# A change to a kernel

A Trainium2 kernel in Tile. Each change is traced through the code before it is run; then its result is given, and at the end why.

## The inputs

From the reference program:

~~~python
D_MODEL = 2048
BATCH = 1
SEQ = 512
DEPTH = 1
PLE_DIM = 256
HG_HEADS = 8
HG_DK = 128
HG_DV = 128
HG_WIDTH = HG_HEADS * HG_DK
HG_CHUNK = 64
MLA_HEADS = 8
MLA_NOPE = 128
MLA_ROPE = 64
MLA_V = 128
MLA_Q_LORA = 512
MLA_KV_LORA = 512
MLA_QK = MLA_NOPE + MLA_ROPE
ROPE_THETA = 10000.0
ATTN_BLOCK = 128
PEER_HEADS = 8
PEER_NKEYS = 128
PEER_N = PEER_NKEYS * PEER_NKEYS
PEER_QDIM = 256
PEER_TOPK = 16
PEER_BLOCK = 128
IN_SIZES = (HG_WIDTH, HG_WIDTH, HG_WIDTH, HG_WIDTH,
            MLA_Q_LORA, MLA_KV_LORA, MLA_ROPE, D_MODEL, D_MODEL)
IN_WIDTH = 4 * HG_WIDTH + MLA_Q_LORA + MLA_KV_LORA + MLA_ROPE + 2 * D_MODEL
NORM_EPS = 1e-6
MASK_VALUE = -1e30
kernel_name = "hybrid_hgrn2_mla_peer_block"
_drawn_inputs = setup_inputs
def setup_inputs(seed: int = 0) -> dict:
    key = jax.random.key(seed)
    ks = jax.random.split(key, 24)
    f32 = jnp.float32
    def nrm(k, shape, scale):
        return jax.random.normal(k, shape, f32) * scale
    def gain(k, shape):
        return 1.0 + 0.05 * jax.random.normal(k, shape, f32)
    L, D = DEPTH, D_MODEL
    return {
        "x": nrm(ks[0], (BATCH, SEQ, D), 1.0),
        "p": nrm(ks[1], (DEPTH, BATCH, SEQ, PLE_DIM), 1.0),
        "positions": jnp.broadcast_to(jnp.arange(SEQ, dtype=jnp.int32), (BATCH, SEQ)),
        "norm_mix": gain(ks[2], (L, D)),
        "w_in": nrm(ks[3], (L, D, IN_WIDTH), D ** -0.5),
        "lb_logits": nrm(ks[4], (DEPTH + 1, HG_WIDTH), 0.5),
        "hg_norm": gain(ks[5], (L, HG_WIDTH)),
        "mla_q_norm": gain(ks[6], (L, MLA_Q_LORA)),
        "mla_kv_norm": gain(ks[7], (L, MLA_KV_LORA)),
        "w_uq": nrm(ks[8], (L, MLA_Q_LORA, MLA_HEADS * MLA_QK), MLA_Q_LORA ** -0.5),
        "w_ukv": nrm(ks[9], (L, MLA_KV_LORA, MLA_HEADS * (MLA_NOPE + MLA_V)), MLA_KV_LORA ** -0.5),
        "w_a": nrm(ks[10], (L, HG_WIDTH, D), HG_WIDTH ** -0.5),
        "w_b": nrm(ks[11], (L, MLA_HEADS * MLA_V, D), (MLA_HEADS * MLA_V) ** -0.5),
        "w_o": nrm(ks[12], (L, D, D), D ** -0.5),
        "norm_ffn": gain(ks[13], (L, D)),
        "peer_wq": nrm(ks[14], (L, D, PEER_HEADS * PEER_QDIM), D ** -0.5),
        "peer_k1": nrm(ks[15], (L, PEER_NKEYS, PEER_QDIM // 2), (PEER_QDIM // 2) ** -0.5),
        "peer_k2": nrm(ks[16], (L, PEER_NKEYS, PEER_QDIM // 2), (PEER_QDIM // 2) ** -0.5),
        "peer_u": nrm(ks[17], (L, PEER_N, D), D ** -0.5),
        "peer_v": nrm(ks[18], (L, PEER_N, D), PEER_HEADS ** -0.5),
        "norm_ple": gain(ks[19], (L, D)),
        "w_pg": nrm(ks[20], (L, D, D), D ** -0.5),
        "w_pe": nrm(ks[21], (L, PLE_DIM, D), PLE_DIM ** -0.5),
        "norm_final": gain(ks[22], (D,)),
    }
def setup_inputs(seed=0):
    import zlib
    import numpy as np
    out = dict(_drawn_inputs(seed))
    spreads = {}
    factors = {'mla_q_norm': 5.445,
     'mla_kv_norm': 4.662,
     'norm_ple': 95.568,
     'hg_norm': 6.267,
     'norm_ffn': 3.33}
    for name, (base, spread) in spreads.items():
        noise = np.random.default_rng([zlib.crc32(name.encode()), seed]).standard_normal(out[name].shape)
        drawn = base * np.exp(spread * noise) if base else spread * noise
        out[name] = __import__('jax').numpy.asarray(drawn.astype(out[name].dtype))
    for name, factor in factors.items():
        out[name] = (out[name] * factor).astype(out[name].dtype)
    return out
~~~

## The kernel

This version passes the check below. Parts that the changes do not touch are left out, as marked.

~~~python
import math
from contextlib import ExitStack
import numpy as np
import concourse.bass as bass
import concourse.tile as tile
from concourse import mybir
from concourse._compat import with_exitstack
F32 = mybir.dt.float32
F32R = mybir.dt.float32r
U32 = mybir.dt.uint32
I32 = mybir.dt.int32
AF = mybir.ActivationFunctionType
OP = mybir.AluOpType
AX = mybir.AxisListType
PSUM = bass.MemoryType.PSUM
DRAM = bass.MemoryType.DRAM
T = 512
D = 2048
KT = 16
NA = 128
NB = T - NA
NJ = 8
RAW, SPLIT = 4, 4
TC = 32
EPS = 1e-6
NEG = -1e30
TWO_PI = 2.0 * math.pi
def _pieces(value, count, bits):
    out, rest = [], value
    for _ in range(count - 1):
        m, e = math.frexp(rest)
        p = math.ldexp(math.floor(m * 2 ** bits), e - bits)
        out.append(p)
        rest -= p
    out.append(float(np.float32(rest)))
    return out
@with_exitstack
def kernel_body(ctx: ExitStack, tc: tile.TileContext, a, dbg=None):
    nc = tc.nc
    dbg = dbg or {}
    V, S, G, TE = nc.vector, nc.scalar, nc.gpsimd, nc.tensor
    def flat(t):
        return t.rearrange("p a b -> p (a b)")
    const = ctx.enter_context(tc.tile_pool(name="const", bufs=1, side="left"))
    ws = ctx.enter_context(tc.tile_pool(name="ws", bufs=1, side="left"))
    tmp = ctx.enter_context(tc.tile_pool(name="tmp", bufs=2, side="left"))
    psA = ctx.enter_context(tc.tile_pool(name="psA", bufs=4, space=PSUM))
    psB = ctx.enter_context(tc.tile_pool(name="psB", bufs=4, space=PSUM))
    dram = ctx.enter_context(tc.tile_pool(name="dram", bufs=1, space=DRAM))
    def acc():
        return psA.tile([128, 512], F32, name="acc")
    def mx():
        return psB.tile([128, 512], F32, name="mx")
    def t2(name="t2", bufs=6):
        return tmp.tile([128, 512], F32, name="t2", bufs=bufs)
    class Ring:
        def __init__(self, pool, n, shape, dt, name):
            self.tiles = [pool.tile(shape, dt, name=f"{name}{i}") for i in range(n)]
            self.at = 0
        def __call__(self):
            t = self.tiles[self.at % len(self.tiles)]
            self.at += 1
            return t
    raws = Ring(ws, RAW, [128, 1024], F32, "raw")
    his = Ring(ws, SPLIT, [128, 1024], F32R, "hi")
    los = Ring(ws, SPLIT, [128, 1024], F32R, "lo")
    class Stream:
        def __init__(self, src, now=True):
            self.raw, self.parts = [], []
            for h in range(2):
                raw = raws()
                nc.sync.dma_start(raw, src[:, h * 1024:(h + 1) * 1024])
                self.raw.append(raw)
            if now:
                self.split()
        def split(self):
            for raw in self.raw:
                hi, lo = his(), los()
                S.activation(hi, raw, AF.Copy)
                V.tensor_tensor(lo, raw, hi.bitcast(F32), op=OP.subtract)
                self.parts.append((hi, lo))
        def part(self, i, n):
            w = 2048 // n
            h, o = divmod(i * w, 1024)
            hi, lo = self.parts[h]
            return hi[:, o:o + w], lo[:, o:o + w]
    class Ahead:
        def __init__(self, srcs):
            self.srcs = list(srcs)
            self.loaded, self.ready = [], []
            self.load()
            self.load()
            self.split()
        def load(self):
            if self.srcs:
                self.loaded.append(Stream(self.srcs.pop(0), now=False))
        def split(self):
            if self.loaded:
                w = self.loaded.pop(0)
                w.split()
                self.ready.append(w)
        def step(self):
            self.load()
            self.split()
            return self.ready.pop(0)
    def mm3(out, lh, ll, rh, rl, start, stop):
        TE.matmul(out, lhsT=lh, rhs=rh, start=start, stop=False)
        TE.matmul(out, lhsT=lh, rhs=rl, start=False, stop=False)
        TE.matmul(out, lhsT=ll, rhs=rh, start=False, stop=stop)
    def split(hi, lo, src, gain=None):
        if gain is None:
            S.activation(hi, src, AF.Copy)
            V.tensor_tensor(lo, src, hi.bitcast(F32), op=OP.subtract)
        else:
            S.activation(hi, src, AF.Copy, scale=gain)
            V.scalar_tensor_tensor(lo, src, gain, hi.bitcast(F32), op0=OP.mult, op1=OP.subtract)
    def cols_proj(src, xh, xl, kt=KT):
        w = Stream(src)
        ps = acc()
        for k in range(kt):
            mm3(ps, *w.part(k, kt), xh[:, k], xl[:, k], k == 0, k == kt - 1)
        return ps
    def rows_proj(srcs, blocks, before=None):
        ps = [acc() for _ in blocks]
# ... lines 125 to 136 left out
    def rstd_cols(ss, n, name):
        nb = ss.shape[-1]
        rc = tmp.tile([128, 4], F32, name=name, bufs=1)[:, :nb]
        m = tmp.tile([128, 4], F32, name="rc_m", bufs=1)[:, :nb]
        t = tmp.tile([128, 4], F32, name="rc_t", bufs=1)[:, :nb]
        S.activation(rc, ss, AF.Sqrt, scale=1.0 / n, bias=eps)
        V.tensor_scalar(m, ss, 1.0 / n, EPS, op0=OP.mult, op1=OP.add)
        V.reciprocal(rc, rc)
        V.tensor_tensor(t, m, rc, op=OP.mult)
        V.tensor_tensor(t, t, rc, op=OP.mult)
        V.tensor_scalar(t, t, -0.5, 1.5, op0=OP.mult, op1=OP.add)
        V.tensor_tensor(rc, rc, t, op=OP.mult)
        return rc
    def sums_over_features(sq):
        ps = mx()
        for b in range(4):
            TE.matmul(ps[:, b:b + 1], lhsT=sq[:, b * 128:(b + 1) * 128], rhs=ones[:, :1],
                      start=True, stop=True)
        return ps[:, :4]
    def rows_of(rc, out):
        nb = rc.shape[-1]
        dg = t2()[:, :nb * 128]
        for b in range(nb):
            V.tensor_scalar(dg[:, b * 128:(b + 1) * 128], ident, rc[:, b:b + 1], None, op0=OP.mult)
        ps = mx()[:, :nb * 128]
        TE.matmul(ps, lhsT=ones, rhs=dg, start=True, stop=True)
        S.activation(out, ps, AF.Copy)
        return out
    class SumSq:
        def __init__(self, acc=None):
            self.acc = tmp.tile([128, T], F32, name="sqacc", bufs=1) if acc is None else acc
            self.n = 0
        def add(self, x):
            if self.n == 0:
                S.activation(self.acc, x, AF.Square)
            else:
                s = t2()
                S.activation(s, x, AF.Square)
                V.tensor_tensor(self.acc, self.acc, s, op=OP.add)
            self.n += 1
    def dump(name, src):
        if name in dbg:
            nc.sync.dma_start(dbg[name], src)
    cst = const.tile([128, 770], F32, name="cst")
    nc.gpsimd.dma_start(cst, a["consts"])
    CM, M3, negmask = cst[:, 0:256], cst[:, 256:384], cst[:, 384:512]
    ident, iota, freq, sgn = cst[:, 512:640], cst[:, 640:768], cst[:, 768:769], cst[:, 769:770]
    tril = const.tile([128, 128], U32, name="tril")
    gains = const.tile([128, 80], F32, name="gains")
# ... lines 186 to 188 left out
    ones = const.tile([128, 128], F32, name="ones")
    V.memset(ones, 1.0)
    eps = const.tile([128, 1], F32, name="eps")
    V.memset(eps, EPS)
    V.tensor_copy(tril, CM[:, 128:256])
    ga_s = [dram.tile([128, T], F32, name=f"ga{i}") for i in range(16)]
    gb_s = [dram.tile([128, T], F32, name=f"gb{i}") for i in range(16)]
    oa_s = [dram.tile([128, T], F32, name=f"oa{i}") for i in range(8)]
    ob_s = [dram.tile([128, T], F32, name=f"ob{i}") for i in range(8)]
    x1_s = [dram.tile([128, T], F32, name=f"x1s{i}") for i in range(16)]
    sc_s = [dram.tile([128, 2048], F32, name=f"sc{i}") for i in range(4)]
    pe_s = [dram.tile([128, T], F32, name=f"pe{i}") for i in range(16)]
    z_s = dram.tile([128 // NJ, 128, NJ, NB], F32, name="z_s")
    G_s = dram.tile([NB // TC, 128, 128 * TC], F32, name="G_s")
    xpool = tc.alloc_tile_pool(name="xpool", bufs=1, side="right")
    xh = xpool.tile([128, KT, T], F32R, name="xh")
    xl = xpool.tile([128, KT, T], F32R, name="xl")
    def x_chunk(k):
        r = t2()
        nc.sync.dma_start(r, a["xT"][k])
        split(xh[:, k], xl[:, k], r, g_mix[:, k:k + 1])
    xblocks = [(xh[:, :, b * 128:(b + 1) * 128], xl[:, :, b * 128:(b + 1) * 128]) for b in range(4)]
    hg = tc.alloc_tile_pool(name="hg", bufs=1, side="left")
    ss = tmp.tile([128, 4], F32, name="ss", bufs=1)
    ss2 = tmp.tile([128, 2, 4], F32, name="ss2", bufs=1)
    def x_stats():
        for b in range(4):
            for h in range(2):
                xr = raws()
                nc.sync.dma_start(xr, a["x"][b * 128:(b + 1) * 128, h * 1024:(h + 1) * 1024])
                S.activation(xr, xr, AF.Square, accum_out=ss2[:, h, b:b + 1])
        V.tensor_tensor(ss, ss2[:, 0], ss2[:, 1], op=OP.add)
        rc = rstd_cols(ss, D, "rc_mix")
        rr = const.tile([128, T], F32, name="rr_mix")
        rows_of(rc, rr)
        return rc, rr
    def lower_bound(cs):
        lbt = hg.tile([128, 2, 512], F32, name="lbt")
# ... lines 227 to 234 left out
        V.tensor_tensor(e1, e0, e1, op=OP.add)
# ... lines 236 to 240 left out
    for i in range(2):
        t = hg.tile([128, 4, 128], F32, name=f"abuf{i}")
# ... lines 243 to 245 left out
    for hh in range(2):
# ... lines 247 to 252 left out
        g_t = hg.tile([128, 4, 512], F32, name="g_t")
        k_t = hg.tile([128, 4, 512], F32, name="k_t")
        v_t = hg.tile([128, 4, 512], F32, name="v_t")
        qT = hg.tile([128, 4, T], F32, name="qT")
        ogT = hg.tile([128, 4, T], F32, name="ogT")
# ... lines 258 to 265 left out
        for b in range(4):
            S.activation(v_t[:, b], ps_i[b], AF.Copy, scale=rc_mix[:, b:b + 1])
        for c in range(4):
            ps = cols_proj(a["w_q"][hh * 4 + c], xh, xl)
# ... lines 270 to 280 left out
        for h in range(4):
            hs = slice(h * 128, (h + 1) * 128)
            kT_ps = mx()
            for b in range(4):
                TE.transpose(kT_ps[:, b * 128:(b + 1) * 128], k_t[:, b, hs], ident)
            kT = hg.tile([128, T], F32, name="kT", bufs=4)
            S.activation(kT, kT_ps, AF.Copy)
            kTs.append(kT)
        for b in range(4):
            dps = mx()
            TE.matmul(dps, lhsT=M3, rhs=g_t[:, b], start=True, stop=True)
            e4 = t2()
            S.activation(e4, dps, AF.Exp)
            V.tensor_tensor(k_t[:, b], k_t[:, b], e4, op=OP.mult)
        for h in range(4):
            head = hh * 4 + h
            hs = slice(h * 128, (h + 1) * 128)
            e1 = hg.tile([128, 4, 128], F32, name="e1", bufs=2)
            e3 = hg.tile([128, 4, 128], F32, name="e3", bufs=1)
            qe = hg.tile([128, T], F32, name="qe", bufs=1)
            e2 = hg.tile([128, 4, 128], F32, name="e2", bufs=2)
            for bb in range(2):
                bps = mx().rearrange("p (b m t) -> p b m t", b=2, m=2)
                for b in range(2):
                    TE.matmul(bps[:, b], lhsT=g_t[:, bb * 2 + b, hs], rhs=CM, start=True, stop=True)
                o = slice(bb * 2, bb * 2 + 2)
                S.activation(e1[:, o], bps[:, :, 0], AF.Exp)
                S.activation(e2[:, o], bps[:, :, 0], AF.Exp, scale=-1.0)
                S.activation(e3[:, o], bps[:, :, 1], AF.Exp)
            qin, kin, eb = flat(e1), flat(e2), flat(e3)
            V.tensor_tensor(qin, qin, qT[:, h], op=OP.mult)
            V.tensor_tensor(kin, kin, kTs[h], op=OP.mult)
            V.tensor_tensor(qe, eb, qT[:, h], op=OP.mult)
            A_ps = mx()
            for b in range(4):
                bs = slice(b * 128, (b + 1) * 128)
                TE.matmul(A_ps[:, bs], lhsT=kin[:, bs], rhs=qin[:, bs], start=True, stop=True)
            ab = abuf[head % 2]
            for b in range(4):
                V.copy_predicated(ab[:, b], tril, A_ps[:, b * 128:(b + 1) * 128])
            states = [None]
            for n in range(7):
                dS = psB.tile([128, 512], F32, name="mx")
                r = slice((n % 2) * 64, (n % 2) * 64 + 64)
                TE.matmul(dS[:, :128], lhsT=k_t[r, n // 2, hs], rhs=v_t[r, n // 2, hs],
                          start=True, stop=True)
                st = hg.tile([128, 128], F32, name="st", bufs=10)
                if n == 0:
                    S.activation(st, dS[:, :128], AF.Copy)
                else:
                    V.scalar_tensor_tensor(st, states[-1], eb[:, n * 64 + 63:n * 64 + 64], dS[:, :128],
                                           op0=OP.mult, op1=OP.add)
                states.append(st)
            o_ps = mx()
            for b in range(4):
                bs = slice(b * 128, (b + 1) * 128)
                TE.matmul(o_ps[:, bs], lhsT=v_t[:, b, hs], rhs=ab[:, b], start=True, stop=False,
                          skip_group_check=True)
                for n in (2 * b, 2 * b + 1):
                    if n:
                        ns = slice(n * 64, n * 64 + 64)
                        TE.matmul(o_ps[:, ns], lhsT=states[n], rhs=qe[:, ns], start=False,
                                  stop=n == 2 * b + 1, skip_group_check=True)
            sq = t2()
            S.activation(sq, o_ps, AF.Square)
            ms = mx()
            TE.matmul(ms, lhsT=ones, rhs=sq, start=True, stop=True)
            S.activation(sq, ms, AF.Ln, scale=1.0 / 128, bias=eps)
            S.activation(sq, sq, AF.Exp, scale=-0.5)
            V.scalar_tensor_tensor(sq, o_ps, g_hg[:, head:head + 1], sq, op0=OP.mult, op1=OP.mult)
            V.tensor_tensor(sq, sq, ogT[:, h], op=OP.mult)
            nc.sync.dma_start(oa_s[head], sq)
            dump(f"oa{head}", sq)
    hg.release()
    def gate_proj(src, dst):
        ps = cols_proj(src, xh, xl)
        t = t2()
        V.tensor_tensor(t, ps, rr_mix, op=OP.mult)
        nc.sync.dma_start(dst, t)
    ml = tc.alloc_tile_pool(name="ml", bufs=1, side="left")
    lat = {}
    for name, src, gain in (("q", "w_mq", g_q), ("kv", "w_mkv", g_kv)):
        ch = ml.tile([128, 4, T], F32R, name=f"ch_{name}")
        cl = ml.tile([128, 4, T], F32R, name=f"cl_{name}")
        sq = SumSq()
        for c in range(4):
# ... lines 367 to 369 left out
            sq.add(t)
            split(ch[:, c], cl[:, c], t, gain[:, c:c + 1])
        rc = rstd_cols(sums_over_features(sq.acc), 512, f"rc_{name}")
        rr = ml.tile([128, T], F32, name=f"rr_{name}")
        rows_of(rc, rr)
        lat[name] = (ch, cl, rc, rr)
    cosT = ml.tile([128, T], F32, name="cosT")
    sinT = ml.tile([128, T], F32, name="sinT")
    pos_i = tmp.tile([128, T], I32, name="t2", bufs=6)
# ... lines 379 to 381 left out
    V.tensor_scalar(ang, ang, freq, None, op0=OP.mult)
# ... lines 383 to 388 left out
    S.activation(w, ang, AF.Sin, scale=0.5)
    V.tensor_tensor(w, w, w, op=OP.mult)
    V.tensor_scalar(cosT, w, -2.0, 1.0, op0=OP.mult, op1=OP.add)
    V.tensor_scalar(sinT, sinT, sgn, None, op0=OP.mult)
    dump("cosT", cosT)
    dump("sinT", sinT)
    krope = ml.tile([128, T], F32, name="krope")
    ps = cols_proj(a["w_kr"][0], xh, xl)
# ... lines 397 to 399 left out
    V.tensor_tensor(t, ps, t, op=OP.mult)
# ... lines 401 to 404 left out
    qh, ql, _, rr_q = lat["q"]
    vh, vl, rc_kv, rr_kv = lat["kv"]
    qscale = 1.0 / math.sqrt(192.0)
    V.tensor_scalar(rr_q, rr_q, qscale, None, op0=OP.mult)
    V.tensor_tensor(cosT, cosT, rr_q, op=OP.mult)
    V.tensor_tensor(sinT, sinT, rr_q, op=OP.mult)
    vblocks = [(vh[:, :, b * 128:(b + 1) * 128], vl[:, :, b * 128:(b + 1) * 128]) for b in range(4)]
    for hp in range(4):
        w = Stream(a["w_uq"][hp])
        def lat_cols(c, rh, rl):
            ps = acc()
            s = slice(c * 128, c * 128 + 128)
            for k in range(4):
                hi, lo = w.part(k, 4)
                mm3(ps, hi[:, s], lo[:, s], rh[:, k], rl[:, k], k == 0, k == 3)
            return ps
        qn = ml.tile([128, 2, T], F32, name="qn", bufs=2)
        qr = ml.tile([128, T], F32, name="qr", bufs=2)
        kn = ml.tile([128, 2, T], F32, name="kn", bufs=2)
        vv = ml.tile([128, 4, 256], F32, name="vv", bufs=2)
        for c in range(2):
            V.tensor_tensor(qn[:, c], lat_cols(c, qh, ql), rr_q, op=OP.mult)
        V.tensor_tensor(qr, lat_cols(2, qh, ql), cosT, op=OP.mult)
        t = t2()
        V.tensor_tensor(t, lat_cols(3, qh, ql), sinT, op=OP.mult)
        V.tensor_tensor(qr, qr, t, op=OP.add)
# ... lines 431 to 446 left out
        for c in range(2):
# ... lines 448 to 450 left out
            for qb in range(4):
# ... lines 452 to 457 left out
                st = tmp.tile([128, 4], F32, name="sm", bufs=4)
# ... lines 459 to 483 left out
    opool = tc.alloc_tile_pool(name="opool", bufs=1, side="right")
    ypool = tc.alloc_tile_pool(name="ypool", bufs=1, side="left")
    oh = opool.tile([128, 16, T], F32R, name="oh")
    ol = opool.tile([128, 16, T], F32R, name="ol")
# ... lines 488 to 491 left out
    yh = ypool.tile([128, 16, T], F32R, name="yh")
    yl = ypool.tile([128, 16, T], F32R, name="yl")
    for mt in range(0, 16, 2):
        ps = []
# ... lines 496 to 514 left out
    x1pool = tc.alloc_tile_pool(name="x1pool", bufs=1, side="right")
    x1 = x1pool.tile([128, 16, T], F32, name="x1")
    ph = x1pool.tile([128, 2, T], F32R, name="ph")
    pl = x1pool.tile([128, 2, T], F32R, name="pl")
    for k in range(2):
        r = t2()
        nc.sync.dma_start(r, a["pT"][k])
        split(ph[:, k], pl[:, k], r)
    sq = SumSq()
    for mt in range(16):
        r = t2()
        nc.sync.dma_start(r, a["xT"][mt])
        ps = cols_proj(a["w_o"][mt], yh, yl)
# ... lines 528 to 530 left out
        dump(f"x1{mt}", x1[:, mt])
    ypool.release()
    hpool = tc.alloc_tile_pool(name="hpool", bufs=1, side="left")
    hBh = hpool.tile([128, 16, NB], F32R, name="hBh")
    hBl = hpool.tile([128, 16, NB], F32R, name="hBl")
    hrow = hpool.tile([128, D], F32, name="hrow")
    hApool = tc.alloc_tile_pool(name="hApool", bufs=1, side="left")
    hAh = hApool.tile([128, 16, NA], F32R, name="hAh")
    hAl = hApool.tile([128, 16, NA], F32R, name="hAl")
    for m in range(16):
        if m % 8 == 0:
            w = Stream(a["w_pe"][m // 8])
        pe_ps = mx()
        for k in range(2):
            mm3(pe_ps, *w.part((m % 8) * 2 + k, 16), ph[:, k], pl[:, k], k == 0, k == 1)
        t = t2()
        S.activation(t, pe_ps, AF.Copy)
        nc.sync.dma_start(pe_s[m], t)
        if m == 3:
            rc = rstd_cols(sums_over_features(sq.acc), D, "rc_ffn")
        if m == 8:
            rr = rows_of(rc, x1pool.tile([128, T], F32, name="rr_ffn"))
    for c in range(4):
        hT_ps = mx()
        for k in range(4):
            kt = c * 4 + k
            t = t2()
            V.scalar_tensor_tensor(t, x1[:, kt], g_ffn[:, kt:kt + 1], rr, op0=OP.mult, op1=OP.mult)
            split(hAh[:, kt], hAl[:, kt], t[:, :NA])
            split(hBh[:, kt], hBl[:, kt], t[:, NA:])
            TE.transpose(hT_ps[:, k * 128:k * 128 + 128], t[:, :NA], ident)
        S.activation(hrow[:, c * 512:(c + 1) * 512], hT_ps, AF.Copy)
    dump("hrow", hrow)
    x1pool.release()
    gpool = tc.alloc_tile_pool(name="gpool", bufs=1, side="right")
    upool = tc.alloc_tile_pool(name="upool", bufs=1, side="right")
    kk_t = upool.tile([128, 2, 128], F32, name="kk_t")
    nc.scalar.dma_start(kk_t, a["kT"].rearrange("h c k -> c h k"))
    hblocks = [(hAh, hAl)] + [(hBh[:, :, b * 128:(b + 1) * 128], hBl[:, :, b * 128:(b + 1) * 128])
                              for b in range(3)]
    def topk16(val, idx, src, width):
        scr = upool.tile([128, 256], F32, name="scr", bufs=2)
        V.max(val[:, 0:8], src)
        V.max_index(idx[:, 0:8], val[:, 0:8], src)
        V.match_replace(scr[:, :width], val[:, 0:8], src, -3.0e38)
        V.max(val[:, 8:16], scr[:, :width])
        V.max_index(idx[:, 8:16], val[:, 8:16], scr[:, :width])
    scores_A = []
    def topk(b, i1o, i2o, gate):
        t = {}
        def start():
            t["scores"] = upool.tile([128, 16, 128], F32, name="scores")
            if b:
                nc.sync.dma_start(flat(t["scores"]), sc_s[b])
            else:
                scores_A.append(t["scores"])
            for n, shape, dt in (("val", [128, 16, 16], F32), ("idx", [128, 16, 16], U32),
                                 ("idf", [128, 16, 16], F32), ("cv", [128, 8, 16], F32),
                                 ("ci", [128, 8, 16], U32), ("cu", [128, 2, 8, 16], U32),
                                 ("cf", [128, 2, 8, 16], F32), ("sm8", [128, 8], F32)):
                t[n] = upool.tile(shape, dt, name=n)
        def halves(i):
            for k in range(i, i + 2):
                topk16(t["val"][:, k], t["idx"][:, k], t["scores"][:, k], 128)
        def cands(h):
            v4 = t["val"].rearrange("p (h s) k -> p h s k", s=2)
            cand = t2().rearrange("p (h x y) -> p h x y", h=2, x=16)
            for c in range(1):
                V.tensor_tensor(cand[:, c], v4[:, h + c, 0, :, None].to_broadcast([128, 16, 16]),
                                v4[:, h + c, 1, None, :].to_broadcast([128, 16, 16]), op=OP.add)
            for c in range(1):
                topk16(t["cv"][:, h + c], t["ci"][:, h + c], flat(cand[:, c]), 256)
        def decode():
            V.tensor_copy(flat(t["idf"]), flat(t["idx"]))
            V.tensor_scalar(t["cu"][:, 0], t["ci"], 4, None, op0=OP.logical_shift_right)
            V.tensor_scalar(t["cu"][:, 1], t["ci"], 15, None, op0=OP.bitwise_and)
            V.tensor_copy(t["cf"], t["cu"])
        def lookup(s, h0, out):
            i4 = t["idf"].rearrange("p (h s) k -> p h s k", s=2)
            for h in range(h0, h0 + 2):
                eq = t2().rearrange("p (x y) -> p x y", y=16)[:, :16]
                V.tensor_tensor(eq, t["cf"][:, s, h, :, None].to_broadcast([128, 16, 16]),
                                iota[:, None, :16].to_broadcast([128, 16, 16]), op=OP.is_equal)
                V.tensor_tensor(eq, eq, i4[:, h, s, None, :].to_broadcast([128, 16, 16]), op=OP.mult)
                V.tensor_reduce(out[:, h * 16:h * 16 + 16], eq, axis=AX.X, op=OP.add)
        def gates():
            cv = t["cv"]
            g3 = gate.rearrange("p (h k) -> p h k", k=16)
            V.tensor_tensor(g3, cv, cv[:, :, 0:1].to_broadcast([128, 8, 16]), op=OP.subtract)
            S.activation(gate, gate, AF.Exp)
            V.tensor_reduce(t["sm8"], g3, axis=AX.X, op=OP.add)
            V.reciprocal(t["sm8"], t["sm8"])
            V.tensor_tensor(g3, g3, t["sm8"][:, :, None].to_broadcast([128, 8, 16]), op=OP.mult)
        steps = [(0, start)]
        steps += [(2.5, lambda i=i: halves(i)) for i in range(0, 16, 2)]
# ... lines 626 to 630 left out
    gateA = gpool.tile([128, 128], F32, name="gateA")
    eA = gpool.tile([128, 128], U32, name="eA")
    zA = gpool.tile([128, 128], F32, name="zA")
    def prep_A():
        i1 = upool.tile([128, 128], F32, name="i1", bufs=2)
        i2 = upool.tile([128, 128], F32, name="i2", bufs=2)
        def experts():
            V.scalar_tensor_tensor(i1, i1, 128.0, i2, op0=OP.mult, op1=OP.add)
            V.tensor_copy(eA, i1)
            gather(a["peer_u"], 0)
            gather(a["peer_u"], 1)
            dump("eA", eA)
            dump("gateA", gateA)
        return topk(0, i1, i2, gateA) + [(1, experts)]
    rows = Ring(gpool, 2, [128, D], F32, "row")
    in_flight = {}
    def gather(tab, s):
        row = rows()
        G.indirect_dma_start(out=row, out_offset=None, in_=tab,
                             in_offset=bass.IndirectOffsetOnAxis(ap=eA[:, s:s + 1], axis=0))
        in_flight[s] = row
    def dot_u(s):
        row = in_flight.pop(s)
        V.scalar_tensor_tensor(row, row, 1.0, hrow, op0=OP.mult, op1=OP.mult,
                               accum_out=zA[:, s:s + 1])
        if s + 2 < 128:
            gather(a["peer_u"], s + 2)
        else:
            gather(a["peer_v"], s + 2 - 128)
    hkT, nhkT = {}, {}
    after_pe, after_pe_next, hold = [], [], [0]
    def prep_B(b):
        i1 = upool.tile([128, 128], F32, name="i1", bufs=2)
        i2 = upool.tile([128, 128], F32, name="i2", bufs=2)
        gt = upool.tile([128, 128], F32, name="gt", bufs=1)
        def turn():
            hkT[b] = upool.tile([128, 3, 128], F32, name="hkT", bufs=2)
            nhkT[b] = upool.tile([128, 128], F32, name="nhkT", bufs=2)
            def pe():
                ps = mx()
                for n, t in enumerate((i1, i2, gt)):
                    TE.transpose(ps[:, n * 128:n * 128 + 128], t, ident)
                def act():
                    S.activation(flat(hkT[b]), ps[:, :384], AF.Copy)
                    S.activation(nhkT[b], ps[:, :128], AF.Copy, scale=-1.0)
                return act
            after_pe.append(lambda: after_pe_next.append(pe))
            hold[0] = 2
        return topk(b + 1, i1, i2, gt) + [(0, turn)]
    stage = [None]
    def gate_tokens(t0):
        if t0 % TC == 0:
            stage[0] = upool.tile([128, 128, TC], F32, name="stage", bufs=1)
        st = stage[0]
        hot = []
        for i in range(4):
            b, t = divmod(t0 + i, 128)
            l = upool.tile([128, 128], F32, name="ohl", bufs=8)
            r = upool.tile([128, 128], F32, name="ohr", bufs=8)
            S.activation(l, iota, AF.Abs, bias=nhkT[b][:, t:t + 1])
            S.activation(l, l, AF.Relu, scale=-1.0, bias=ones[:, :1])
            V.tensor_scalar(r, iota, hkT[b][:, 1, t:t + 1], hkT[b][:, 2, t:t + 1],
                            op0=OP.is_equal, op1=OP.mult)
            hot.append((l, r))
        def pe():
            ps = mx()
            for i, (l, r) in enumerate(hot):
                TE.matmul(ps[:, i * 128:i * 128 + 128], lhsT=l, rhs=r, start=True, stop=True)
            def act():
                o = t0 % TC
                S.activation(st[:, :, o:o + 4], ps.rearrange("p (t j) -> p j t", t=4), AF.Copy)
                if o == TC - 4:
                    nc.scalar.dma_start(G_s[t0 // TC], flat(st))
            return act
        after_pe.append(pe)
        if t0 % TC == TC - 4:
            hold[0] = 2
    def merge(*lists):
        order = [((i + 0.5) / len(l), n, i) for n, l in enumerate(lists) for i in range(len(l))]
        return [lists[n][i] for _, n, i in sorted(order)]
    quads = [[(2, lambda t=t: gate_tokens(t)) for t in range(b * 128, (b + 1) * 128, 4)] for b in range(3)]
    first = prep_A()
    work = prep_B(0) + merge(prep_B(1), quads[0]) + merge(prep_B(2), quads[1]) + quads[2]
    total = sum(c for c, _ in work)
    ordered = tc.manual_schedule()
    ordered.__enter__()
    NU = 128
    NGRP = 128 // NJ
    ahead = Ahead([a["wq"][cg, q] for cg in range(4) for q in range(4)] + [a["uT"][j] for j in range(NU)]
                  + [a["vB"][divmod(n, 8)] for n in range(128)] + [a["w_pg"][i] for i in range(16)])
    first.pop(0)[1]()
    def scores_evac(ps):
        qs = []
        for b in range(4):
            q = t2()
            S.activation(q, ps[b], AF.Copy)
            qs.append(q)
        return qs
    def scores_turn(qs):
        out = []
        for q in qs:
            qT_ps = mx()
            for i in range(4):
                s = slice(i * 128, i * 128 + 128)
                TE.transpose(qT_ps[:, s], q[:, s], ident)
            q2 = t2()
            V.tensor_copy(q2, qT_ps)
            out.append(q2)
        return out
    def scores_mul(cg, q2s):
        for b, q2 in enumerate(q2s):
            sc_ps = mx()
            for i in range(4):
                s = slice(i * 128, i * 128 + 128)
                TE.matmul(sc_ps[:, s], lhsT=q2[:, s], rhs=kk_t[:, i % 2], start=True, stop=True)
            if b == 0:
                S.activation(flat(scores_A[0][:, cg * 4:cg * 4 + 4]), sc_ps, AF.Copy)
            else:
                sc = t2()
                S.activation(sc, sc_ps, AF.Copy)
                nc.scalar.dma_start(sc_s[b][:, cg * 512:(cg + 1) * 512], sc)
    by_group = [[first[2 * cg], first[2 * cg + 1], first[8 + 2 * cg], first[9 + 2 * cg]] for cg in range(4)]
    rest = first[16:]
    pending = None
    for cg in range(4):
        ps = [acc() for _ in range(4)]
        for kq in range(4):
            w = ahead.step()
            if kq == 3 and cg:
                for _, f in by_group[cg - 1]:
                    f()
            for k in range(4):
                hi, lo = w.part(k, 4)
                kt = kq * 4 + k
                for b, (bh, bl) in enumerate(hblocks):
                    TE.matmul(ps[b], lhsT=bh[:, kt], rhs=hi, start=kt == 0, stop=False)
                    TE.matmul(ps[b], lhsT=bh[:, kt], rhs=lo, start=False, stop=False)
                    TE.matmul(ps[b], lhsT=bl[:, kt], rhs=hi, start=False, stop=kt == KT - 1)
            if cg and kq == 0:
                pending = scores_turn(pending)
            if cg and kq == 1:
                scores_mul(cg - 1, pending)
        pending = scores_evac(ps)
    hApool.release()
    spent = 0.0
    late = []
    NF = 7
    start_up = {2: by_group[3][:3], 3: by_group[3][3:] + rest[:3], 4: rest[3:6], 5: rest[6:9], 6: rest[9:]}
    dots = list(range(128))
    def finish(z, j):
        zg = t2()[:, :NB]
        S.activation(zg, z, AF.Gelu)
        nc.scalar.dma_start(z_s[j // NJ, :, j % NJ], zg)
    upool_open = True
    zts = gts = ahs = als = None
    NQ = 4
    aT, parts_in = {}, {}
    def act_load(grp, q):
        js = slice(q * NQ, (q + 1) * NQ)
        zt, gt = zts(), gts()
        nc.sync.dma_start(zt, z_s[grp, :, js])
        o = (grp * NJ + q * NQ) * TC
        nc.sync.dma_start(gt.rearrange("p t j i -> p t (j i)"),
                          G_s.rearrange("t p x -> p t x")[:, :, o:o + NQ * TC])
        parts_in[grp, q] = (zt, gt)
    def act_mul(grp, j):
        zt, gt = parts_in[grp, j // NQ]
        zj = zt[:, j % NQ].rearrange("p (t i) -> p t i", i=TC)
        V.tensor_tensor(zj, zj, gt[:, :, j % NQ], op=OP.mult)
    def act_split(grp, j):
        zt, _ = parts_in[grp, j // NQ]
        aT[grp, j] = (ahs(), als())
        split(*aT[grp, j], zt[:, j % NQ])
    for j in range(NU):
        cur = ahead.step()
        for f in late:
            f()
        late = []
        for _, f in start_up.get(j, ()):
            f()
        if j >= NF:
            n = j + 1 - NF
            hold[0] = max(0, hold[0] - 1)
            while work and spent < total * n / (NU - 6 - NF) and not hold[0] and len(after_pe) < 2:
                c, f = work.pop(0)
                f()
                spent += c
            while dots and 129 - len(dots) <= 128 * n / (NU - 1 - NF) + 1e-9:
                dot_u(dots.pop(0))
        z = acc()[:, :NB]
        for k in range(KT):
            mm3(z, *cur.part(k, KT), hBh[:, k], hBl[:, k], k == 0, k == KT - 1)
        late.append(lambda z=z, j=j: finish(z, j))
        if j == 0:
            pending = scores_turn(pending)
        if j == 1:
            scores_mul(3, pending)
        todo = after_pe + after_pe_next
        after_pe.clear()
        after_pe_next.clear()
        for f in todo:
            g = f()
            if g:
                late.append(g)
        if not work and upool_open and j >= NU - 4:
            for f in late[1:]:
                f()
            late = late[:1]
            upool.release()
            upool_open = False
            vwA = tc.alloc_tile_pool(name="vwA", bufs=1, side="right")
            zts = Ring(vwA, 2, [128, 4, NB], F32, "zt")
            gts = Ring(vwA, 2, [128, NB // TC, 4, TC], F32, "gt")
            vwB = tc.alloc_tile_pool(name="vwB", bufs=1, side="right")
            ahs = Ring(vwB, NJ, [128, NB], F32R, "ah")
            als = Ring(vwB, NJ, [128, NB], F32R, "al")
            for q in range(NJ // NQ):
                act_load(0, q)
        elif not upool_open:
            for _ in range(4):
                if len(aT) < NJ:
                    q = len(aT)
                    act_mul(0, q)
                    act_split(0, q)
    for f in late:
        f()
    assert not work and not dots and not upool_open
    dump("zA", zA)
    hpool.release()
    V_ = tc.alloc_tile_pool(name="vpool", bufs=1, side="left")
    outA = V_.tile([128, D], F32, name="outA")
    x2 = V_.tile([128, 16, T], F32, name="x2")
    accT = x2[:, :, NA:]
    coef = V_.tile([128, 128], F32, name="coef")
    vwC = tc.alloc_tile_pool(name="vwC", bufs=1, side="left")
    for r, name in ((ahs, "ah"), (als, "al")):
        r.tiles = [r.tiles[(r.at + i) % NJ] for i in range(NJ)]
        r.tiles = r.tiles + [vwC.tile([128, NB], F32R, name=f"{name}x{i}") for i in range(NJ)]
        r.at = NJ
    assert len(aT) == NJ
    def axpy_v(s):
        row = in_flight.pop(s)
        if s == 0:
            V.tensor_scalar(outA, row, coef[:, 0:1], None, op0=OP.mult)
        else:
            V.scalar_tensor_tensor(outA, row, coef[:, s:s + 1], outA, op0=OP.mult, op1=OP.add)
        if s + 2 < 128:
            gather(a["peer_v"], s + 2)
    S.activation(coef, zA, AF.Gelu)
    V.tensor_tensor(coef, coef, gateA, op=OP.mult)
    def add_up(ps, d):
        V.tensor_tensor(accT[:, d], accT[:, d], ps, op=OP.add)
    def v_products(cur, grp, half):
        ps = acc()[:, :NB]
        for j in range(NJ):
            mm3(ps, *cur.part(half * NJ + j, 2 * NJ), *aT[grp, j], j == 0, j == NJ - 1)
        return ps
    late = []
    axpys = list(range(128))
    NV = (NGRP - 1) * 8
    for grp in range(NGRP - 1):
        for dp in range(8):
            n = grp * 8 + dp
            if dp % NQ == 0:
                act_load(grp + 1, dp // NQ)
            if grp == 0:
                for d in (dp * 2, dp * 2 + 1):
# ... lines 898 to 901 left out
            late = []
            act_mul(grp + 1, dp)
            while axpys and 129 - len(axpys) <= 128 * (n + 1) / NV + 1e-9:
                axpy_v(axpys.pop(0))
            act_split(grp + 1, dp)
            for half in range(2):
                ps = v_products(cur, grp, half)
                f = lambda ps=ps, d=dp * 2 + half: add_up(ps, d)
                if half:
                    late.append(f)
                else:
                    f()
    assert not axpys
# ... lines 915 to 918 left out
    tl = tc.alloc_tile_pool(name="tl", bufs=1, side="right")
    x2h = [tl.tile([128, T], F32R, name=f"x2h{d}") for d in range(16)]
    x2l = [tl.tile([128, T], F32R, name=f"x2l{d}") for d in range(16)]
# ... lines 922 to 940 left out
        ps = [v_products(cur, NGRP - 1, half) for half in range(2)]
# ... lines 942 to 950 left out
    fl = tc.alloc_tile_pool(name="fl", bufs=1, side="left")
    rr_fin = fl.tile([128, T], F32, name="rr_fin")
    sq_fin = SumSq(fl.tile([128, T], F32, name="sq_fin"))
    def gated(mt, ps, pe, s, then=lambda: None):
        t = t2()
        V.tensor_tensor(t[:, s], ps, rr[:, s], op=OP.mult)
        S.activation(t[:, s], t[:, s], AF.Sigmoid)
        then()
        V.tensor_tensor(t[:, s], t[:, s], pe[:, s], op=OP.mult)
        V.tensor_tensor(x2[:, mt, s], x2[:, mt, s], t[:, s], op=OP.add)
    def scaled(mt, s):
        S.activation(x2[:, mt, s], x2[:, mt, s], AF.Copy, scale=g_fin[:, mt:mt + 1])
    def epilogue(mt, ps, pe):
        gated(mt, ps, pe, slice(0, T))
        sq_fin.add(x2[:, mt])
        scaled(mt, slice(0, T))
    later = []
    for mt in range(16):
# ... lines 969 to 977 left out
        ps = acc()
        for k in range(KT):
            mm3(ps, *cur.part(k, KT), x2h[k], x2l[k], k == 0, k == KT - 1)
            if mt == 0 and k == 11:
                rc = rstd_cols(sums_over_features(sq.acc), D, "rc_ple")
            if mt == 1 and k == 3:
                rr = rows_of(rc, fl.tile([128, T], F32, name="rr_ple"))
        f = lambda mt=mt, ps=ps, pe=pe: epilogue(mt, ps, pe)
        (later if mt == 0 else late).append(f)
    assert not late
    H = T // 2
    q15 = t2()
    def last_gate(h, ps, then):
        s = slice(h * H, h * H + H)
        gated(15, ps, pe, s, then)
        S.activation(q15[:, s], x2[:, 15, s], AF.Square)
        scaled(15, s)
    def last_sums(h):
        sums = mx()
        for b in range(2):
            bs = slice(h * H + b * 128, h * H + b * 128 + 128)
            TE.matmul(sums[:, b:b + 1], lhsT=sq_fin.acc[:, bs], rhs=ones[:, :1], start=True, stop=False)
            TE.matmul(sums[:, b:b + 1], lhsT=q15[:, bs], rhs=ones[:, :1], start=False, stop=True)
        return rstd_cols(sums[:, :2], D, f"rc_fin{h}")
    def out_steps(h):
        s = slice(h * H, h * H + H)
        def scale(m):
            V.tensor_tensor(x2[:, m, s], x2[:, m, s], rr_fin[:, s], op=OP.mult)
            if m % 4 == 3:
                o = slice(m - 3, m + 1)
                nc.sync.dma_start(a["out"].rearrange("m p t -> p m t")[:, o, s], x2[:, o, s])
        return [lambda m=m: scale(m) for m in range(16)]
    def last_products(h, at):
        ps = acc()[:, :H]
        s = slice(h * H, h * H + H)
        for k in range(KT):
            if k in at:
                at[k]()
            mm3(ps, *cur.part(k, KT), x2h[k][:, s], x2l[k][:, s], k == 0, k == KT - 1)
        return ps
    steps = out_steps(0)
    ps0 = last_products(0, {})
    last_gate(0, ps0, lambda: None)
    rc0 = []
    ps1 = last_products(1, {8: lambda: rc0.append(last_sums(0)),
                            14: lambda: rows_of(rc0[0], rr_fin[:, :H])})
    def fill(n):
        for _ in range(min(n, len(steps))):
            steps.pop(0)()
    fill(3)
    last_gate(1, ps1, lambda: fill(2))
    fill(4)
    rc1 = last_sums(1)
    fill(16)
    rows_of(rc1, rr_fin[:, H:])
    for f in out_steps(1):
        f()
    ordered.__exit__(None, None, None)
    fl.release()
    V_.release()
    tl.release()
def _layout(i):
    def arr(n):
        return np.asarray(i[n])
    def cols(w, kt=KT):
        m = w.shape[1] // 128
        return np.ascontiguousarray(w.reshape(kt, 128, m, 128).transpose(2, 1, 0, 3)).reshape(m, 128, kt * 128)
    def rows(w):
        c = w.shape[1] // 512
        return np.ascontiguousarray(
            w.reshape(4, 4, 128, c, 512).transpose(3, 0, 2, 1, 4)).reshape(c, 4, 128, 2048)
    def lat(w):
        return np.ascontiguousarray(w.reshape(4, 128, 512).transpose(1, 0, 2)).reshape(128, 2048)
    def gain(g):
        return np.ascontiguousarray(g.reshape(-1, 128).T)
# ... lines 1053 to 1082 left out
    def pairs(w, kt, n):
        c = cols(w, kt)
        return np.ascontiguousarray(c.reshape(-1, n, 128, kt * 128).transpose(0, 2, 1, 3)).reshape(-1, 128, 2048)
# ... lines 1086 to 1102 left out
    same = (t[:, None] // 64) == (t[None, :] // 64)
# ... lines 1104 to 1115 left out
def kernel(**inputs):
# ... lines 1117 to 1121 left out
    for name, arr in _layout(inputs).items():
        arr = np.ascontiguousarray(arr)
        arrays[f"in_{name}_dram"] = arr
        aps[name] = nc.dram_tensor(f"in_{name}_dram", arr.shape, mybir.dt.from_np(arr.dtype),
                                   kind="ExternalInput").ap()
    aps["out"] = nc.dram_tensor("out_0_dram", (16, 128, T), F32, kind="ExternalOutput").ap()
# ... lines 1128 to 1133 left out
~~~

## The check

Each version is built for the chip and then run in the instruction-level simulator with its race detector on. The run must end, and the outputs must be finite and agree with the reference within bounds. A version can fail by a data race, a semaphore race, a deadlock, NaN or inf, wrong values, a read of memory that it has not written, or a refusal by the build. The simulator fills memory that was never written with NaN and refuses most reads of bytes that still belong to an earlier tile. Tile gives a tile its slot at its first write; tiles of one tag take their slots in the order in which the code first writes them, while other ready work may be reordered; a deadlock over slots is found when the kernel is built.

## Change 1, to the kernel above

~~~diff
--- before.py
+++ after.py
@@ -45,12 +45,15 @@
     ws = ctx.enter_context(tc.tile_pool(name="ws", bufs=1, side="left"))
     tmp = ctx.enter_context(tc.tile_pool(name="tmp", bufs=2, side="left"))
     psA = ctx.enter_context(tc.tile_pool(name="psA", bufs=4, space=PSUM))
-    psB = ctx.enter_context(tc.tile_pool(name="psB", bufs=4, space=PSUM))
+    psB = tc.alloc_tile_pool(name="psB", bufs=4, space=PSUM)
     dram = ctx.enter_context(tc.tile_pool(name="dram", bufs=1, space=DRAM))
     def acc():
         return psA.tile([128, 512], F32, name="acc")
+    psW = None
     def mx():
-        return psB.tile([128, 512], F32, name="mx")
+        return wide()[:, :512] if psW else psB.tile([128, 512], F32, name="mx")
+    def wide():
+        return psW.tile([128, 1024], F32, name="wide")
     def t2(name="t2", bufs=6):
         return tmp.tile([128, 512], F32, name="t2", bufs=bufs)
     class Ring:
@@ -320,7 +323,7 @@
                 V.copy_predicated(ab[:, b], tril, A_ps[:, b * 128:(b + 1) * 128])
             states = [None]
             for n in range(7):
-                dS = psB.tile([128, 512], F32, name="mx")
+                dS = mx()
                 r = slice((n % 2) * 64, (n % 2) * 64 + 64)
                 TE.matmul(dS[:, :128], lhsT=k_t[r, n // 2, hs], rhs=v_t[r, n // 2, hs],
                           start=True, stop=True)
@@ -569,7 +572,7 @@
     hblocks = [(hAh, hAl)] + [(hBh[:, :, b * 128:(b + 1) * 128], hBl[:, :, b * 128:(b + 1) * 128])
                               for b in range(3)]
     def topk16(val, idx, src, width):
-        scr = upool.tile([128, 256], F32, name="scr", bufs=2)
+        scr = upool.tile([128, 256], F32, name="scr", bufs=1)
         V.max(val[:, 0:8], src)
         V.max_index(idx[:, 0:8], val[:, 0:8], src)
         V.match_replace(scr[:, :width], val[:, 0:8], src, -3.0e38)
@@ -657,22 +660,24 @@
             gather(a["peer_u"], s + 2)
         else:
             gather(a["peer_v"], s + 2 - 128)
-    hkT, nhkT = {}, {}
+    hkT, nhkT, gparts = {}, {}, {}
     after_pe, after_pe_next, hold = [], [], [0]
     def prep_B(b):
         i1 = upool.tile([128, 128], F32, name="i1", bufs=2)
         i2 = upool.tile([128, 128], F32, name="i2", bufs=2)
         gt = upool.tile([128, 128], F32, name="gt", bufs=1)
         def turn():
-            hkT[b] = upool.tile([128, 3, 128], F32, name="hkT", bufs=2)
-            nhkT[b] = upool.tile([128, 128], F32, name="nhkT", bufs=2)
+            hkT[b] = upool.tile([128, 128], F32, name="hkT", bufs=2)
+            nhkT[b] = upool.tile([128, 128], F32, name="nhkT", bufs=1)
+            gparts[b] = upool.tile([128, 2, 128], F32R, name="gparts", bufs=1)
             def pe():
                 ps = mx()
                 for n, t in enumerate((i1, i2, gt)):
                     TE.transpose(ps[:, n * 128:n * 128 + 128], t, ident)
                 def act():
-                    S.activation(flat(hkT[b]), ps[:, :384], AF.Copy)
                     S.activation(nhkT[b], ps[:, :128], AF.Copy, scale=-1.0)
+                    S.activation(hkT[b], ps[:, 128:256], AF.Copy)
+                    split(gparts[b][:, 0], gparts[b][:, 1], ps[:, 256:384])
                 return act
             after_pe.append(lambda: after_pe_next.append(pe))
             hold[0] = 2
@@ -685,20 +690,23 @@
         hot = []
         for i in range(4):
             b, t = divmod(t0 + i, 128)
-            l = upool.tile([128, 128], F32, name="ohl", bufs=8)
-            r = upool.tile([128, 128], F32, name="ohr", bufs=8)
+            l = upool.tile([128, 128], F32R, name="ohl", bufs=8)
+            r = upool.tile([128, 2, 128], F32R, name="ohr", bufs=8)
             S.activation(l, iota, AF.Abs, bias=nhkT[b][:, t:t + 1])
-            S.activation(l, l, AF.Relu, scale=-1.0, bias=ones[:, :1])
-            V.tensor_scalar(r, iota, hkT[b][:, 1, t:t + 1], hkT[b][:, 2, t:t + 1],
-                            op0=OP.is_equal, op1=OP.mult)
+            S.activation(l, l.bitcast(F32), AF.Relu, scale=-1.0, bias=ones[:, :1])
+            V.scalar_tensor_tensor(r, iota[:, None, :].to_broadcast([128, 2, 128]), hkT[b][:, t:t + 1],
+                                   gparts[b].bitcast(F32)[:, :, t:t + 1].to_broadcast([128, 2, 128]),
+                                   op0=OP.is_equal, op1=OP.mult)
             hot.append((l, r))
         def pe():
-            ps = mx()
+            ps = wide()
             for i, (l, r) in enumerate(hot):
-                TE.matmul(ps[:, i * 128:i * 128 + 128], lhsT=l, rhs=r, start=True, stop=True)
+                TE.matmul(ps[:, i * 256:i * 256 + 256], lhsT=l, rhs=flat(r), start=True, stop=True)
             def act():
                 o = t0 % TC
-                S.activation(st[:, :, o:o + 4], ps.rearrange("p (t j) -> p j t", t=4), AF.Copy)
+                hi, lo = (ps.rearrange("p (t s j) -> p s j t", t=4, s=2)[:, n] for n in range(2))
+                S.activation(st[:, :, o:o + 4], hi, AF.Copy)
+                V.tensor_tensor(st[:, :, o:o + 4], st[:, :, o:o + 4], lo, op=OP.add)
                 if o == TC - 4:
                     nc.scalar.dma_start(G_s[t0 // TC], flat(st))
             return act
@@ -710,7 +718,11 @@
         return [lists[n][i] for _, n, i in sorted(order)]
     quads = [[(2, lambda t=t: gate_tokens(t)) for t in range(b * 128, (b + 1) * 128, 4)] for b in range(3)]
     first = prep_A()
-    work = prep_B(0) + merge(prep_B(1), quads[0]) + merge(prep_B(2), quads[1]) + quads[2]
+    work = prep_B(0)
+    for b in (1, 2):
+        prep = prep_B(b)
+        work += merge(prep[:-1], quads[b - 1]) + prep[-1:]
+    work += quads[2]
     total = sum(c for c, _ in work)
     ordered = tc.manual_schedule()
     ordered.__enter__()
@@ -772,6 +784,8 @@
                 scores_mul(cg - 1, pending)
         pending = scores_evac(ps)
     hApool.release()
+    psB.release()
+    psW = tc.alloc_tile_pool(name="psW", bufs=2, space=PSUM)
     spent = 0.0
     late = []
     NF = 7
@@ -781,7 +795,6 @@
         zg = t2()[:, :NB]
         S.activation(zg, z, AF.Gelu)
         nc.scalar.dma_start(z_s[j // NJ, :, j % NJ], zg)
-    upool_open = True
     zts = gts = ahs = als = None
     NQ = 4
     aT, parts_in = {}, {}
@@ -811,7 +824,7 @@
         if j >= NF:
             n = j + 1 - NF
             hold[0] = max(0, hold[0] - 1)
-            while work and spent < total * n / (NU - 6 - NF) and not hold[0] and len(after_pe) < 2:
+            while work and spent < total * n / (NU - 10 - NF) and not hold[0] and len(after_pe) < 2:
                 c, f = work.pop(0)
                 f()
                 spent += c
@@ -832,29 +845,27 @@
             g = f()
             if g:
                 late.append(g)
-        if not work and upool_open and j >= NU - 4:
+        if j == NU - 7:
             for f in late[1:]:
                 f()
             late = late[:1]
+            assert not work
             upool.release()
-            upool_open = False
             vwA = tc.alloc_tile_pool(name="vwA", bufs=1, side="right")
             zts = Ring(vwA, 2, [128, 4, NB], F32, "zt")
             gts = Ring(vwA, 2, [128, NB // TC, 4, TC], F32, "gt")
             vwB = tc.alloc_tile_pool(name="vwB", bufs=1, side="right")
             ahs = Ring(vwB, NJ, [128, NB], F32R, "ah")
             als = Ring(vwB, NJ, [128, NB], F32R, "al")
-            for q in range(NJ // NQ):
-                act_load(0, q)
-        elif not upool_open:
-            for _ in range(4):
-                if len(aT) < NJ:
-                    q = len(aT)
-                    act_mul(0, q)
-                    act_split(0, q)
+        elif NU - 6 <= j < NU - 6 + NJ // NQ:
+            act_load(0, j - (NU - 6))
+        elif j >= NU - 4:
+            for q in range((j - NU + 4) * NJ // 4, (j - NU + 5) * NJ // 4):
+                act_mul(0, q)
+                act_split(0, q)
     for f in late:
         f()
-    assert not work and not dots and not upool_open
+    assert not dots
     dump("zA", zA)
     hpool.release()
     V_ = tc.alloc_tile_pool(name="vpool", bufs=1, side="left")
@@ -1024,18 +1035,18 @@
     def fill(n):
         for _ in range(min(n, len(steps))):
             steps.pop(0)()
-    fill(3)
+    fill(2)
     last_gate(1, ps1, lambda: fill(2))
     fill(4)
-    rc1 = last_sums(1)
+    rows_of(last_sums(1), rr_fin[:, H:])
     fill(16)
-    rows_of(rc1, rr_fin[:, H:])
     for f in out_steps(1):
         f()
     ordered.__exit__(None, None, None)
     fl.release()
     V_.release()
     tl.release()
+    psW.release()
 def _layout(i):
     def arr(n):
         return np.asarray(i[n])
~~~

### Trace

1. The diff in order.
- psB becomes an explicit pool. `mx()` picks psB, or the first 512 columns of a `wide` tile once psW is set. `wide()` is [128,1024] F32.
- `dS` uses `mx()`. `scr` has bufs 2→1.
- `hkT` shrinks to i2 only, with `nhkT` bufs 1. New `gparts` [128,2,128] F32R, bufs 1, holds the gate's hi and lo.
- `ohl` becomes F32R and `ohr` becomes [128,2,128] F32R. There is one 256-column matmul per token into `wide`, and an evacuation by S plus an add by V.
- `work` puts each turn after the previous quads.
- psB is released and psW (2 bufs) opened after the scores.
- Work pacing ends at NU-10. upool closes at j=121, loads run at 122 and 123, act steps at 124–127.
- At the tail, `rows_of` runs before `fill(16)`. psW is released at the end.

2. PSUM space and name binding. psA holds 4 banks and psB 4. A wide tile is 1024×4 = 4096 bytes, two banks, so 2 bufs take the 4 banks psB gave up; 8 in all. `psW = None` and the later `psW = tc.alloc_tile_pool(...)` are in the same function, and `mx` reads that variable at call time. The last psB users before release are `scores_turn` and `scores_mul` for cg 0–2; what is carried on is `pending`, SBUF tiles from `scores_evac`. Nothing printed holds a psB tile past the release.

3. Can two wide slots deadlock? A `pe` allocates a wide tile whose reader `act` comes only in the next trip's `late`. Three `pe` calls in one trip would put a matmul before the read that frees its slot. Gate tokens stop at `len(after_pe) < 2`. A turn adds only a lambda that, when run after the clears, puts its `pe` in `after_pe_next`. With the turn at trip j, hold is 2; at j+1 it falls to 1 and no work runs, so `todo` is that one `pe`. At j+2 hold is 0. So a trip allocates at most two, and `for f in late: f()` empties both before the next trip's. At j=0 and j=1 the four score tiles are each copied out before the next but one is needed. The bound closes it.

4. Bank edges. Token i writes columns 256i to 256i+255: tokens 0 and 1 fill bank 0, tokens 2 and 3 bank 1. No matmul crosses 2 KiB. Each has `start=True`; the Trainium skill says that this clears bits over the bank and leaves data, and nothing accumulates, so the neighbour's result stays.

5. The evacuation. `p (t s j) -> p s j t` gives for n a [128,128,4] view with steps 1 and 256; n=0 is hi, n=1 lo. S writes hi to `st`, then V reads `st` and lo from PSUM: one PSUM input. V's access depends on S's write, so the two engines do not meet in the banks. The scalar-queue DMA of `stage` now waits on V, whose earlier work depends only on earlier program positions; no cycle.

6. The one-hot operands. `ps` columns 0–127 are i1, 128–255 i2, 256–383 gate. `nhkT` gets -i1, `hkT` i2, and `split` writes gate hi on S and lo on V, again one PSUM input. `l` takes |iota-i1| (integers to 127), then Relu(1-x), 0 or 1: exact even in rounded form. `r` is (iota==i2) times hi, then lo, values already written as F32R, so no further loss. Shapes are all [128,2,128], `flat(r)` is [128,256], and both matmul operands are F32R. hi+lo restores the gate to within the split's residue. Values hold.

7. Single buffers. Does `gparts[1]` or `nhkT[1]` overwrite data that quads[0] still needs? With bufs=1, the write would also wait on reads coded later, a deadlock. The new `work` is `merge(prep[:-1], quads[b - 1]) + prep[-1:]`, and `prep[-1]` is turn, since `topk(...) + [(0, turn)]`. All 32 gate_tokens of quads[0] have issued their S and V reads before turn(1). Turn(1) at j writes at the start of j+2, before that trip's work loop calls quads[1]. First readers follow the writers. `gt` also has one buffer: its transpose runs at j+1, before prep(2) resumes at j+2. `scr` is written and read on V within each call.

8. Is `work` empty at j=121? The threshold reaches total at n=111, j=117. quads[2] is 32 `gate_tokens` calls: at two per trip with one empty trip after each 8, it takes 4+1+4+1+4+1+4 = 19 trips. The cands, lookup and gates costs are left out, so total is not known. With a prep cost near 50, total is 342: the last token before turn(2) is at n=90, j=96; turn at 98; tokens 100 to 118. With prep near 65 the end is about 120. The assert at 121 then holds with little slack; heavier costs would trip it, but no printed line shows them.

9. The ending loop. At 121 `late[1:]` runs any acts still left, so G_s's last DMA is coded before `upool.release()`. Loads at 122 and 123 read z_s[0] and G_s, tracked DRAM tiles written earlier. At 124–127 `q` runs 0–1, 2–3, 4–5, 6–7, after both loads; `len(aT) == NJ` holds. Dots use gpool only.

10. SBUF space. upool changes: ohr +4096, gparts +1024, hkT -2048, nhkT -512, scr -1024, so +1536. Sum with hApool open, padding to 32 bytes:
- const 6528, ws 49152
- tmp 12288 + 2048 + 15×32 = 14816
- hpool 57344, hApool 16384, gpool 1536+16384 = 17920
- upool 1024+8192+6176+2048+512+16384+4096+8192+1024+512+1024+1024 = 50208

The total is 212352. The Trainium skill gives about 208 KiB usable, about 212,800 bytes, leaving about 450 bytes. Tags of const or tmp in left-out lines could eat this; the printed ones fit.

11. The tail. `steps` runs 2+2+4 trips before `last_sums(1)`, and 16 covers the rest. `rows_of` writes only `rr_fin[:, H:]`; remaining steps read `:H`. `last_sums(1)` comes after `last_gate(1)`, which writes q15's second half. Its two wide tiles are read out at once. psW is released before psA's context exit.

12. Weighing. No printed line gives a fault. The tightest places are the space margin of about 450 bytes and the `assert not work`, both resting partly on unseen lines. The riskiest new access is the single-buffered `gparts`, closed by `prep[-1:]` placed after the quads and by `hold[0] = 2`. The forecast is that the version passes, with a refusal by the build as the main alternative.

Verdict before the run: it passes the check (chance of passing: 77 in 100).

### Result

The version passed the check.

## Why change 1 passed

A near version deadlocked:

~~~text
DeadlockException: Deadlock detected!
Tile nhkT_15681 (needed by I-15811, InstActivation from kernel.py::678) is waiting for a slot of tag 'nhkT' (without tag= or offset=, a tile's tag is its name) of pool 'upool' (bufs=1); all of that tag's slots are held by nhkT_12281.
If the tiles on a line above must be live at the same time, raise bufs= for their tag or give some of them another tag.
  line 1135, in kernel: with _tile.TileContext(nc) as tc:
~~~

From that version to this one:

~~~diff
--- before.py
+++ after.py
@@ -719,5 +719,9 @@
     quads = [[(2, lambda t=t: gate_tokens(t)) for t in range(b * 128, (b + 1) * 128, 4)] for b in range(3)]
     first = prep_A()
-    work = prep_B(0) + merge(prep_B(1), quads[0]) + merge(prep_B(2), quads[1]) + quads[2]
+    work = prep_B(0)
+    for b in (1, 2):
+        prep = prep_B(b)
+        work += merge(prep[:-1], quads[b - 1]) + prep[-1:]
+    work += quads[2]
     total = sum(c for c, _ in work)
     ordered = tc.manual_schedule()
~~~

`nhkT` and `gparts` now have `bufs=1`, so block b+1's tile can take the slot only after every reader of block b's. The last of those readers are the `gate_tokens` calls of block b's quads. `work += merge(prep[:-1], quads[b - 1]) + prep[-1:]` puts `turn` behind all 32 of them, and with `hold[0] = 2` the `act` that writes the new tiles runs at the start of trip j+2, before the next quads read them.

The near version merged `turn` along with the rest. Its key is (L-0.5)/L for a prep list of L entries, against 31.5/32 for the last quad. `topk` is partly left out, so L is not printed; any L below 32 puts `turn` before at least the last quad. Then `act` first writes the new `nhkT` while a coded-later `gate_tokens` still reads the old one: writer waits for release, release waits for a reader placed after the writer. The message names this: `nhkT_15681`, needed by `InstActivation`, waits for the single slot held by `nhkT_12281`. That the pair is blocks 1 and 0 is likely.

The rule, that when all of a tag's slots are held one must free before the next tile of that tag is written, is in the message. The earlier kernel had `bufs=2` for both `hkT` and `nhkT`, so the same merge was safe.

On a chip. No chip run of this version is shown, and a pass in the simulator leaves that open.

The trace in hindsight. Step 7 decided it: it foresaw the deadlock and closed it with `prep[-1:]` after the quads.

Step 9 is false in "Dots use gpool only": `dot_u` also reads `hrow`, which is in `hpool`. This is harmless, as `hpool.release()` follows `assert not dots`.

Step 8 rests on guessed prep costs. At 50 its total of 342 and end at 118 recount correctly; at 65 ("about 120") the same method gives the last tokens at trip 121, the very trip of the assert. Step 10's 212352 recounts, but tags in left-out lines were not counted. The pass settles both doubts: `assert not work` held, and the space sufficed.

To carry over. When a tile's `bufs` drops to 1 in a manually ordered schedule, check that the code first writes the next tile of that tag only after the last reader of the previous one, including where a proportional merge interleaves the two lists.
